# A change to a kernel

A Trainium2 kernel in Tile. Each change is traced through the code before it is run; then its result is given, and at the end why.

## The inputs

From the reference program:

~~~python
D_MODEL = 1024
BATCH = 1
SEQ = 512
DEPTH = 2
N_MIXERS = 2
N_HGRN_LAYERS = (DEPTH + 1) // 2
N_ATTN_LAYERS = DEPTH // 2
HGRN_EXPAND = 128
HGRN_HEADS = D_MODEL // HGRN_EXPAND
HGRN_HEAD_K = HGRN_EXPAND
HGRN_HEAD_V = D_MODEL // HGRN_HEADS
HGRN_CHUNK = 32
ATTN_HEAD_DIM = 64
ATTN_HEADS = D_MODEL // (2 * ATTN_HEAD_DIM)
ATTN_BLOCK = 128
ROPE_THETA = 10000.0
MOE_GROUPS = 4
MOE_EXPERTS_PER_GROUP = 8
MOE_EXPERTS = MOE_GROUPS * MOE_EXPERTS_PER_GROUP
MOE_TOP_K = 2
MOE_FF = D_MODEL // 2
MOE_BLOCK = 256
DEEPNORM_ALPHA = (2 * DEPTH) ** 0.25
DEEPNORM_BETA = (8 * DEPTH) ** -0.25
NORM_EPS = 1e-5
kernel_name = "hybrid_hgrn2_diffattn_hmoe_deepnorm"
_drawn_inputs = setup_inputs
def setup_inputs(seed: int = 0) -> dict:
    key = jax.random.key(seed)
    ks = jax.random.split(key, 24)
    D, F, E = D_MODEL, MOE_FF, MOE_EXPERTS
    nrm = lambda k, shape, s: jax.random.normal(k, shape, jnp.float32) * s
    hgrn_w_in = nrm(ks[6], (N_HGRN_LAYERS, D, 4 * D), D ** -0.5)
    hgrn_w_in = hgrn_w_in.at[:, :, 2 * D:3 * D].multiply(DEEPNORM_BETA)
    attn_w_in = nrm(ks[10], (N_ATTN_LAYERS, D, 3 * D), D ** -0.5)
    attn_w_in = attn_w_in.at[:, :, 2 * D:].multiply(DEEPNORM_BETA)
    return {
        "x": nrm(ks[0], (BATCH, SEQ, D), 1.0),
        "c": nrm(ks[1], (BATCH, D), 1.0),
        "ada_w": nrm(ks[2], (DEPTH, D, 6 * D), 0.5 * D ** -0.5),
        "ada_b": nrm(ks[3], (DEPTH, 6 * D), 0.02),
        "ln_g": 1.0 + nrm(ks[4], (DEPTH, 2, D), 0.02),
        "ln_b": nrm(ks[5], (DEPTH, 2, D), 0.02),
        "hgrn_w_in": hgrn_w_in,
        "hgrn_w_out": nrm(ks[7], (N_HGRN_LAYERS, D, D), DEEPNORM_BETA * D ** -0.5),
        "hgrn_lb": nrm(ks[8], (N_HGRN_LAYERS, HGRN_HEADS * HGRN_HEAD_K), 0.5),
        "hgrn_norm_w": 1.0 + nrm(ks[9], (N_HGRN_LAYERS, HGRN_HEAD_V), 0.02),
        "attn_w_in": attn_w_in,
        "attn_w_out": nrm(ks[11], (N_ATTN_LAYERS, D, D), DEEPNORM_BETA * D ** -0.5),
        "attn_lambda": nrm(ks[12], (N_ATTN_LAYERS, 4, ATTN_HEAD_DIM), 0.1),
        "attn_subln_w": 1.0 + nrm(ks[13], (N_ATTN_LAYERS, 2 * ATTN_HEAD_DIM), 0.02),
        "router_g_w": nrm(ks[14], (DEPTH, D, MOE_GROUPS), D ** -0.5),
        "router_g_b": nrm(ks[15], (DEPTH, MOE_GROUPS), 0.01),
        "router_e_w": nrm(ks[16], (DEPTH, D, E), D ** -0.5),
        "router_e_b": nrm(ks[17], (DEPTH, E), 0.01),
        "moe_w1": nrm(ks[18], (DEPTH, E, D, F), D ** -0.5),
        "moe_w3": nrm(ks[19], (DEPTH, E, D, F), D ** -0.5),
        "moe_w2": nrm(ks[20], (DEPTH, E, F, D), DEEPNORM_BETA * F ** -0.5),
    }
def setup_inputs(seed=0):
    import zlib
    import numpy as np
    out = dict(_drawn_inputs(seed))
    spreads = {}
    factors = {'ada_b': 4.767,
     'hgrn_norm_w': 146.846,
     'attn_lambda': 8.0,
     'attn_subln_w': 110.116,
     'router_g_b': 198.155,
     'router_e_b': 168.593}
    for name, (base, spread) in spreads.items():
        noise = np.random.default_rng([zlib.crc32(name.encode()), seed]).standard_normal(out[name].shape)
        drawn = base * np.exp(spread * noise) if base else spread * noise
        out[name] = __import__('jax').numpy.asarray(drawn.astype(out[name].dtype))
    for name, factor in factors.items():
        out[name] = (out[name] * factor).astype(out[name].dtype)
    return out
~~~

## The kernel

This version passes the check below. Parts that the changes do not touch are left out, as marked.

~~~python
import functools
import math
from contextlib import ExitStack
import concourse.bass as bass
import concourse.tile as tile
from concourse import mybir
from concourse._compat import with_exitstack
F32 = mybir.dt.float32
F32R = mybir.dt.float32r
BF16 = mybir.dt.bfloat16
I32 = mybir.dt.int32
U8 = mybir.dt.uint8
AF = mybir.ActivationFunctionType
OP = mybir.AluOpType
AX = mybir.AxisListType
PSUM = bass.MemoryType.PSUM
DRAM = bass.MemoryType.DRAM
D = 1024
S = 512
P = 128
NT = S // P
ND = D // P
FF = 512
NF = FF // P
NE = 32
NG = 4
NI = 39
NIP = 40
TINY = 16
BIG = 3.0e38
MAGIC = 12582912.0
ALPHA = 4.0 ** 0.25
EPS = 1e-5
BLOB = (2 * ND * FF + NF * D)
NH = 8
LAMBDA_INIT = 0.8 - 0.6 * math.exp(-0.3)
class Ctx:
    pass
def make_consts(K):
    nc, pool = K.nc, K.consts
    K.ones_f = pool.tile([P, P], F32, name="ones_f")
    nc.vector.memset(K.ones_f, 1.0)
    K.jp = pool.tile([P, P], I32, name="jp")
    nc.gpsimd.iota(K.jp, pattern=[[1, P]], base=0, channel_multiplier=-1)
    K.ident = pool.tile([P, P], F32, name="ident")
    nc.vector.tensor_scalar(K.ident, K.jp, 0.0, None, op0=OP.is_equal)
    K.before = pool.tile([P, P], BF16, name="before")
    nc.vector.tensor_scalar(K.before, K.jp, 0.0, None, op0=OP.is_gt)
    K.ones_b = pool.tile([P, P], BF16, name="ones_b")
    nc.vector.memset(K.ones_b, 1.0)
    K.iota_f = pool.tile([P, P], F32, name="iota_f")
    nc.gpsimd.iota(K.iota_f, pattern=[[1, P]], base=0, channel_multiplier=0,
                   allow_small_or_imprecise_dtypes=True)
    K.iota = pool.tile([P, 2], F32, name="iota_p")
    K.iota_p = K.iota[:, 0:1]
    nc.gpsimd.iota(K.iota_p, pattern=[[0, 1]], base=0, channel_multiplier=1,
                   allow_small_or_imprecise_dtypes=True)
    K.desc = pool.tile([P, NE], F32, name="desc")
    nc.gpsimd.iota(K.desc, pattern=[[-1, NE]], base=NE, channel_multiplier=0,
                   allow_small_or_imprecise_dtypes=True)
    K.tokm = pool.tile([P, 2, NT], F32, name="tokm")
    nc.gpsimd.iota(K.tokm, pattern=[[0, 2], [1, NT]], base=-8, channel_multiplier=0,
                   allow_small_or_imprecise_dtypes=True)
    K.spare = K.iota[:, 1:2]
    nc.vector.tensor_scalar(K.spare, K.iota_p, float(S), None, op0=OP.add)
def rsqrt(*args):
    drain(rsqrt_steps(*args))
def rsqrt_steps(K, pool, out, v, n, table=False):
    nc = K.nc
    t = pool.tile([P, n], F32, name="rs_t", bufs=2)
# ... lines 71 to 86 left out
def load_table(K, func):
    K.nc.scalar.activation(K.dummy[:, 1:2], K.dummy[:, 0:1], func)
def weave(main, *others):
    due = [0.0] * len(others)
    for n, _ in enumerate(main):
        for i, (g, rate, *start) in enumerate(others):
            due[i] += rate if n >= sum(start) else 0.0
            while due[i] >= 1.0:
                due[i] -= 1.0
                if next(g, "end") == "end":
                    due[i] = -1e9
def drain(*gens):
    for g in gens:
        for _ in g:
            pass
def alternate(*gens):
    live = list(gens)
    while live:
        for g in list(live):
            if next(g, "end") == "end":
                live.remove(g)
            else:
                yield
def drain_of(g):
    drain(g)
    return
    yield
def chain(*gens):
    for g in gens:
        yield from g
class Stream:
    def __init__(self, K, blocks, hi=None, lo=None):
        self.K, self.todo, self.ready = K, [(b, j) for b in blocks for j in range(4)], []
        self.hi, self.lo = hi, lo
        self.raws = []
    def fetch(self, n):
        while len(self.raws) < n and self.todo:
            blk, j = self.todo.pop(0)
            raw = self.K.stage.tile([P, 1024], F32, name="raw", bufs=12)
            self.K.nc.sync.dma_start(raw, blk[:, j * 1024:(j + 1) * 1024])
            self.raws.append((raw, j))
    def ahead(self, n):
        while len(self.ready) < n and (self.raws or self.todo):
            K, nc = self.K, self.K.nc
            self.fetch(1)
            raw, j = self.raws.pop(0)
            if self.hi is None:
                hi = K.wp.tile([P, 2, 512], F32R, name="w_hi", bufs=4)
                lo = K.wp.tile([P, 2, 512], F32R, name="w_lo", bufs=4)
            else:
                hi, lo = self.hi[:, 2 * j:2 * j + 2, :], self.lo[:, 2 * j:2 * j + 2, :]
            raw2 = raw.rearrange("p (k n) -> p k n", k=2)
            nc.scalar.activation(hi, raw2, AF.Copy)
            K.lo_eng.tensor_tensor(lo, raw2, hi.bitcast(F32), OP.subtract)
            self.ready.append((hi, lo))
    def take(self):
        self.ahead(3)
        return self.ready.pop(0)
def wout(K, l):
    K.wout = [Stream(K, [K.w_out[l][h]]) for h in range(2)]
    for w in K.wout:
        w.fetch(4)
    yield
    w = K.wout[0]
    w.hi, w.lo = (K.wp.tile([P, ND, 512], F32R, name=n) for n in ("hh", "hl"))
    for w in K.wout:
        for n in range(1, 5):
            w.ahead(n)
            yield
def proj(K, st, psum, hh, hl, rows, done, late=False):
    nc = K.nc
    ps = [psum.tile([P, 512], F32, name=f"pj{i}") for i in range(4)]
# ... lines 159 to 178 left out
def proj_rows(K, st, psum, hh, hl, done):
    nc = K.nc
    st.ahead(4)
    W = [st.ready.pop(0) for _ in range(4)]
    yield
    for t in range(NT):
        ps = psum.tile([P, 512], F32, name=f"pj{t}")
# ... lines 186 to 195 left out
def ada_half(K, l, s, pool):
    nc = K.nc
    acc = K.ap.tile([P, 512], F32, name="ada_acc", bufs=2)
    for j in range(4):
        w = K.stage.tile([P, 1024], F32, name="raw", bufs=12)
# ... lines 201 to 215 left out
def ada_cols_end(K, psum, tag, acc, l, v, h, out, plus):
    nc = K.nc
    s = 2 * v + h
    ps = psum.tile([P, 512], F32, name=tag)
    for c in range(4):
        nc.tensor.matmul(ps[:, c:c + 1], acc[:, c * P:(c + 1) * P], K.ones_f[:, 0:1], start=True, stop=True)
    nc.vector.scalar_tensor_tensor(out[:, 4 * h:4 * h + 4], ps[:, 0:4], plus,
                                   K.ada_bT[l][:, 4 * s:4 * s + 4], op0=OP.add, op1=OP.add)
def ada_cols_pe(K, psum, tag, l, v, h, out, plus):
    nc = K.nc
    s = 2 * v + h
    ps = psum.tile([P, 512], F32, name=tag)
    for j in range(4):
        w = K.stage.tile([P, 1024], F32, name="raw", bufs=12)
# ... lines 230 to 235 left out
    r = K.ap.tile([1, 512], F32, name="ada_b", bufs=2)
    nc.scalar.activation(r, ps[0:1, :], AF.Copy)
    ps = psum.tile([P, 512], F32, name=tag)
    for c in range(4):
        nc.tensor.matmul(ps[:, c:c + 1], r[:, c * P:(c + 1) * P], K.ones_f[0:1, 0:1], start=True, stop=True)
    nc.vector.scalar_tensor_tensor(out[:, 4 * h:4 * h + 4], ps[:, 0:4], plus,
                                   K.ada_bT[l][:, 4 * s:4 * s + 4], op0=OP.add, op1=OP.add)
    yield
def ada_row_end(K, psum, tag, acc, l, v, h, plus):
    nc = K.nc
    s = 2 * v + h
    b = K.ap.tile([1, 512], F32, name="ada_b", bufs=2)
    nc.sync.dma_start(b, K.ada_b[l:l + 1, s * 512:(s + 1) * 512])
    ps = psum.tile([P, 512], F32, name=tag)
    nc.tensor.matmul(ps[0:1, :], K.ones_f[:, 0:1], acc, start=True, stop=True)
    nc.vector.scalar_tensor_tensor(b, ps[0:1, :], plus, b, op0=OP.add, op1=OP.add)
    nc.gpsimd.dma_start(K.mod[l][v:v + 1, h * 512:(h + 1) * 512], b)
def ada(K, psum, tag, parts):
    last = None
    for i, (l, v, h, plus, out) in enumerate(parts):
        acc = yield from ada_half(K, l, 2 * v + h, l == 0 and i % 2)
        yield
        if last:
            last()
            yield
        if out is None:
            last = functools.partial(ada_row_end, K, psum, tag, acc, l, v, h, plus)
        else:
            last = functools.partial(ada_cols_end, K, psum, tag, acc, l, v, h, out, plus)
    last()
    yield
def hgrn(K, pool, psum, st, hh, hl, o):
    nc = K.nc
    lbv = pool.tile([P, 8 * 4], F32, name="lbv")
    nc.sync.dma_start(lbv[:, 0:8], K.hgrn_lb)
    e, r, lb, oml = (lbv[:, 8 * i:8 * i + 8] for i in range(4))
    z = pool.tile([P, 8], F32, name="lbz")
    nw = pool.tile([P, P], F32, name="nw")
    nc.sync.dma_start(nw, K.hgrn_norm.to_broadcast([P, P]))
    masks = pool.tile([P, 8, P], U8, name="masks")
    Ad = [pool.tile([P, 4, P], F32, name=f"Ad{i}") for i in range(2)]
    for a in Ad:
        nc.gpsimd.memset(a, 0.0)
    ss = pool.tile([P, NH, NT], F32, name="ss")
    rs = pool.tile([P, NH, NT], F32, name="rs")
    v, qfk = {}, {}
    def consts():
        nc.vector.tensor_tensor(z, e, e, OP.subtract)
        nc.scalar.activation(z, z, AF.Exp)
        nc.vector.reciprocal(r, z)
        nc.vector.tensor_tensor(z, z, r, OP.mult)
        nc.vector.tensor_tensor(lb, z, z, OP.subtract)
        nc.vector.tensor_scalar(oml, lb, -1.0, 1.0, op0=OP.mult, op1=OP.add)
        tmp = pool.tile([P, 512], F32, name="ada_acc", bufs=2).bitcast(I32)
        it, ip, xs, gt = (tmp[:, i * P:(i + 1) * P] for i in range(4))
        nc.gpsimd.iota(it, pattern=[[1, P]], base=0, channel_multiplier=0)
        nc.gpsimd.iota(ip, pattern=[[0, P]], base=0, channel_multiplier=1)
        nc.vector.tensor_tensor(xs, it, ip, OP.bitwise_xor)
        nc.vector.tensor_tensor(gt, it, ip, OP.is_gt)
        nc.vector.tensor_tensor(xs, xs, gt, OP.mult)
        for i in range(7):
            m = 1 << i
            nc.vector.tensor_scalar(gt, xs, float(2 * m), None, op0=OP.is_lt)
            nc.vector.scalar_tensor_tensor(masks[:, i, :], xs, float(m), gt, op0=OP.is_ge, op1=OP.mult)
        nc.vector.tensor_tensor(masks[:, 7, :], it, ip, OP.is_equal)
    def q_done(half):
        def f(i, ps):
            t = pool.tile([P, S], F32, name="q", bufs=6)
            nc.scalar.activation(t, ps, AF.Copy)
            qfk[4 * half + i] = [t]
        return f
    def z_done(half):
        def g(i, ps):
            h = 4 * half + i
            f = pool.tile([P, S], F32, name="f", bufs=6)
            k = pool.tile([P, S], F32, name="k", bufs=6)
            nc.scalar.activation(f, ps, AF.Sigmoid)
            nc.scalar.activation(k, ps, AF.Sigmoid, scale=-1.0)
            nc.vector.scalar_tensor_tensor(f, k, lb[:, h:h + 1], f, op0=OP.mult, op1=OP.add)
            nc.vector.tensor_scalar(k, k, oml[:, h:h + 1], None, op0=OP.mult)
            qfk[h] += [f, k]
        return g
    def v_done(half):
        def g(t, ps):
            if t == 0:
                v[half] = pool.tile([P, NT, 512], F32, name="v")
            nc.scalar.activation(v[half][:, t, :], ps, AF.Copy)
        return g
    def scan(h):
        q, f, k = qfk[h]
        A = Ad[h % 2]
        def scores():
            return psum.tile([P, 4, P], F32, name="sc", bufs=2)
        sc = scores()
        for b in range(4):
            c = slice(b * P, (b + 1) * P)
            nc.tensor.matmul(sc[:, b, :], k[:, c], q[:, c], start=True, stop=True)
        nc.vector.tensor_tensor(q, q, f, OP.mult)
        nc.vector.copy_predicated(A, masks[:, 7, None, :].to_broadcast([P, 4, P]), sc)
        yield
        F = f
        Ao = pool.tile([P, 6, P], F32, name="Ao", bufs=2)
        for i in range(9):
            m = 1 << i
            nb = S // (2 * m)
            sc = scores()
            if i < 7:
                n = P // (2 * m)
                qv = q.rearrange("p (b n w m) -> p b n w m", b=4, n=n, w=2)
                for b in range(4):
                    nc.tensor.matmul(sc[:, b, 0:64], k[:, b * P:(b + 1) * P], qv[:, b, :, 1, :],
                                     start=True, stop=True)
            elif i == 7:
                for b in range(2):
                    nc.tensor.matmul(sc[:, b, :], k[:, 2 * b * P:(2 * b + 1) * P],
                                     q[:, (2 * b + 1) * P:(2 * b + 2) * P], start=True, stop=True)
            else:
                for s in range(2):
                    nc.tensor.matmul(sc[:, 2 * s:2 * s + 2, :], k[:, s * P:(s + 1) * P], q[:, 2 * P:4 * P],
                                     start=True, stop=True)
            if i < 8:
                Fv = F.rearrange("p (b w) -> p b w", w=2)
                qw = q.rearrange("p (b w m) -> p b w m", b=nb, w=2)
                kw = k.rearrange("p (b w m) -> p b w m", b=nb, w=2)
                nc.vector.tensor_tensor(qw[:, :, 1, :], qw[:, :, 1, :],
                                        Fv[:, :, 0:1].to_broadcast([P, nb, m]), OP.mult)
                nc.vector.tensor_tensor(kw[:, :, 0, :], kw[:, :, 0, :],
                                        Fv[:, :, 1:2].to_broadcast([P, nb, m]), OP.mult)
                if i < 7:
                    F2 = pool.tile([P, nb], F32, name=f"F{i}", bufs=2)
                    nc.vector.tensor_tensor(F2, Fv[:, :, 0], Fv[:, :, 1], OP.mult)
                    F = F2
            if i < 7:
                mk = masks[:, i, :].rearrange("p (n w m) -> p n w m", n=n, w=2)[:, None, :, 1, :]
                ov = A.rearrange("p b (n w m) -> p b n w m", n=n, w=2)[:, :, :, 1, :]
                nc.vector.copy_predicated(ov, mk.to_broadcast([P, 4, n, m]),
                                          sc[:, :, 0:64].rearrange("p b (n m) -> p b n m", n=n))
            elif i == 7:
                nc.scalar.activation(Ao[:, 0:2, :], sc[:, 0:2, :], AF.Copy)
            else:
                nc.scalar.activation(Ao[:, 2:6, :], sc, AF.Copy)
            yield
        off = {(0, 1): 0, (2, 3): 1, (0, 2): 2, (0, 3): 3, (1, 2): 4, (1, 3): 5}
        po = psum.tile([P, NT, P], F32, name="po")
        vh, vc = v[h // 4], slice((h % 4) * P, (h % 4 + 1) * P)
        for t in range(NT):
            for s in range(t + 1):
                a = A[:, t, :] if s == t else Ao[:, off[s, t], :]
                nc.tensor.matmul(po[:, t, :], a, vh[:, s, vc], start=(s == 0), stop=(s == t))
        nc.vector.tensor_copy(o[:, :, h * P:(h + 1) * P], po)
        sq = pool.tile([P, P], F32, name="sq")
        for t in range(NT):
            nc.scalar.activation(sq, po[:, t, :], AF.Square, accum_out=ss[:, h, t:t + 1])
        yield
    def scans(half):
        for p in range(2):
            h = 4 * half + 2 * p
            yield from alternate(scan(h), scan(h + 1))
    def g_done(half):
        def f(t, ps):
            g = pool.tile([P, 512], F32, name="ada_acc", bufs=2)
            c = slice(half * 512, half * 512 + 512)
            nc.scalar.activation(g, ps, AF.Sigmoid)
            nc.vector.tensor_tensor(g, g, ps, OP.mult)
            nc.vector.tensor_tensor(o[:, t, c], o[:, t, c], g, OP.mult)
        return f
    def finish(h0, n, table=False):
        hs = slice(h0, h0 + n)
        sv, rv = (x[:, hs, :].rearrange("p h t -> p (h t)") for x in (ss, rs))
        nc.vector.tensor_scalar(sv, sv, 1.0 / P, EPS, op0=OP.mult, op1=OP.add)
        rsqrt(K, pool, rv, sv, n * NT, table)
        yield
        for t in range(NT):
            for h in range(h0, h0 + n):
                c = slice(h * P, (h + 1) * P)
                nc.vector.scalar_tensor_tensor(o[:, t, c], o[:, t, c], rs[:, h, t:t + 1], nw,
                                               op0=OP.mult, op1=OP.mult)
            yield
    def block(rows, done, late=False):
        return proj(K, st, psum, hh, hl, rows, done, late)
    mod = ada(K, psum, "ada", [(0, i, h, float(i == 4), None) for i in (2, 4, 3, 5) for h in range(2)]
              + [(1, i, h, float(i), K.h1s[1] if i else K.h1b[1]) for i in (0, 1) for h in range(2)])
    b0 = block(False, q_done(0))
    consts()
    yield b0
    weave(chain(b0, block(False, z_done(0)), block(True, v_done(0))), (mod, 0.75))
    attn_consts(K)
    s = chain(scans(0), scans(1))
    K.lo_eng = nc.gpsimd
    weave(chain(block(False, q_done(1), True), block(False, z_done(1))), (s, 1.2), (mod, 0.4))
    f0 = finish(0, 4)
    weave(chain(block(True, v_done(1)), block(True, g_done(0))), (s, 1.55), (f0, 0.4, 8), (mod, 0.5))
    K.lo_eng = nc.vector
    drain(s)
    K.wsteps = wout(K, 0)
    weave(chain(proj_rows(K, st, psum, hh, hl, g_done(1))), (finish(4, 4), 1.0), (mod, 1.0))
    drain(mod)
    next(K.wsteps)
    load_table(K, AF.Sqrt)
def attn_consts(K):
    nc, pool = K.nc, K.consts
    t = K.stage.tile([P, 1024], F32, name="raw", bufs=12)
    lp, pr = (t[:, i * 256:i * 256 + 256].rearrange("p (a b) -> p a b", a=4) for i in range(2))
    nc.sync.dma_start(lp.rearrange("p a b -> p (a b)"), K.attn_lambda.to_broadcast([P, 256]))
    nc.vector.tensor_tensor(pr[:, 0:2, :], lp[:, 0:4:2, :], lp[:, 1:4:2, :], OP.mult)
    ls = pool.tile([P, 2], F32, name="ls")
    nc.vector.tensor_reduce(ls, pr[:, 0:2, :], AX.X, OP.add)
    nc.scalar.activation(ls, ls, AF.Exp)
    nlam = pool.tile([P, 1], F32, name="nlam")
    nc.vector.tensor_scalar(nlam, ls[:, 0:1], LAMBDA_INIT, None, op0=OP.add)
    nc.vector.tensor_tensor(nlam, ls[:, 1:2], nlam, OP.subtract)
    wn = pool.tile([P, P], F32, name="wn")
    nc.sync.dma_start(wn, K.attn_subln.to_broadcast([P, P]))
    nc.vector.tensor_scalar(wn, wn, 1.0 - LAMBDA_INIT, None, op0=OP.mult)
    cos = pool.tile([P, NT, 32], F32, name="cos")
    sin = pool.tile([P, NT, 32], F32, name="sin")
    nc.sync.dma_start(cos, K.rope[0])
    nc.sync.dma_start(sin, K.rope[1])
    ident_b = pool.tile([P, P], BF16, name="ident_b")
    nc.vector.tensor_copy(ident_b, K.ident)
    causal = pool.tile([P, P], BF16, name="causal")
    nc.vector.tensor_scalar(causal, K.jp, 0.0, -1e30, op0=OP.is_gt, op1=OP.mult)
    K.attn = nlam, wn, cos, sin, ident_b, causal
def attention(K, pool, psum, st, hh, hl, o):
    nc = K.nc
    nlam, wn, cos, sin, ident_b, causal = K.attn
    ss, rs = ([K.wp.tile([P, NT, 4], F32, name=f"{n}{i}") for i in range(2)] for n in ("ss", "rs"))
    v = [pool.tile([P, NT, 512], F32, name=f"v{i}") for i in range(2)]
    T, due = {}, []
    def qk_done(name, half):
        def f(t, ps):
            if t == 0:
                T[name, half] = pool.tile([P, 4, S], F32, name=name, bufs=2)
            dst = T[name, half]
            pv = ps.rearrange("p (m w d) -> p m w d", m=8, w=2)
            tt = K.stage.tile([P, 1024], F32, name="raw", bufs=12)
            ta, tb = (tt[:, 512 * j:512 * j + 512].rearrange("p (m w d) -> p m w d", m=8, w=2) for j in range(2))
            for x, f in ((ta, cos), (tb, sin)):
                nc.vector.tensor_tensor(x, pv, f[:, t, None, None, :].to_broadcast([P, 8, 2, 32]), OP.mult)
            for w in range(2):
                nc.gpsimd.tensor_tensor(ta[:, :, w, :], ta[:, :, w, :], tb[:, :, 1 - w, :],
                                        OP.add if w else OP.subtract)
            tf = tt[:, 0:512]
            def turn():
                tr = psum.tile([P, 4, P], F32, name="tr")
                for h in range(4):
                    nc.tensor.transpose(tr[:, h, :], tf[:, h * P:(h + 1) * P], K.ident)
                nc.scalar.activation(dst[:, :, t * P:(t + 1) * P], tr, AF.Copy)
            K.later.append(turn)
        return f
    def v_done(half):
        def f(t, ps):
            nc.scalar.activation(v[half][:, t, :], ps, AF.Copy)
        return f
    def heads(half, units, tags, after):
        qT, kT = T["qT", half], T["kT", half]
        U = {}
        def score(u):
            h, t = units[u]
            names = tags(u)
            n = (t + 1) * P
            sc = []
            for m in range(2):
                r = slice(64 * m, 64 * m + 64)
                x = psum.tile([P, S], F32, name=names[(2 * u + m) % len(names)])
                nc.tensor.matmul(x[:, 0:n], qT[r, h, t * P:n], kT[r, h, 0:n], start=True, stop=False)
                nc.tensor.matmul(x[:, t * P:n], ident_b, causal, start=False, stop=True)
                sc.append(x)
            U[u] = (h, t, n, sc)
        def probs(u):
            h, t, n, sc = U[u]
            z = pool.tile([P, 10], F32, name="st", bufs=4)
            mx, nm, l, c, cc = (z[:, 2 * j:2 * j + 2] for j in range(5))
            p = K.stage.tile([P, 1024], F32, name="raw", bufs=12).rearrange("p (m n) -> p m n", m=2)
            for m in range(2):
                nc.vector.tensor_reduce(mx[:, m:m + 1], sc[m][:, 0:n], AX.X, OP.max)
            nc.vector.tensor_scalar(nm, mx, -0.125, None, op0=OP.mult)
            for m in range(2):
                nc.scalar.activation(p[:, m, 0:n], sc[m][:, 0:n], AF.Exp, bias=nm[:, m:m + 1], scale=0.125,
                                     accum_out=l[:, m:m + 1])
            U[u] = (h, t, n, p, l, c, cc)
        def mix(u):
            h, t, n, p, l, c, cc = U[u]
            nc.vector.reciprocal(c, l)
            nc.vector.scalar_tensor_tensor(cc[:, 0:1], c[:, 1:2], nlam, l[:, 0:1], op0=OP.mult, op1=OP.mult)
            nc.vector.scalar_tensor_tensor(p[:, 0, 0:n], p[:, 1, 0:n], cc[:, 0:1], p[:, 0, 0:n],
                                           op0=OP.mult, op1=OP.add)
            tr = psum.tile([P, 4, P], F32, name="tr")
            for s in range(t + 1):
                nc.tensor.transpose(tr[:, s, :], p[:, 0, s * P:(s + 1) * P], K.ident)
            aT = pool.tile([P, 4, P], F32, name="aT", bufs=2)
            nc.scalar.activation(aT[:, 0:t + 1, :], tr[:, 0:t + 1, :], AF.Copy)
            U[u] = (h, t, c, aT)
        def av(u):
            h, t, c, aT = U.pop(u)
            po = psum.tile([P, S], F32, name="po")
            for s in range(t + 1):
                nc.tensor.matmul(po[:, 0:P], aT[:, s, :], v[half][:, s, h * P:(h + 1) * P],
                                 start=(s == 0), stop=(s == t))
            c0 = (4 * half + h) * P
            nc.scalar.activation(o[:, t, c0:c0 + P], po[:, 0:P], AF.Copy, scale=c[:, 0:1])
            sq = pool.tile([P, P], F32, name="sq")
            nc.scalar.activation(sq, po[:, 0:P], AF.Square, scale=c[:, 0:1], accum_out=ss[half][:, t, h:h + 1])
            if u in after:
                due.append(after[u])
        for u in range(len(units) + 3):
            if u < len(units):
                score(u)
            if 0 <= u - 2 < len(units):
                mix(u - 2)
            if u < len(units):
                probs(u)
            if 0 <= u - 3:
                av(u - 3)
            yield
    def finish(half, t0, n, table=False):
        sv, rv = (x[half][:, t0:t0 + n, :].rearrange("p t h -> p (t h)") for x in (ss, rs))
        nc.vector.tensor_scalar(sv, sv, 1.0 / P, EPS, op0=OP.mult, op1=OP.add)
        yield from rsqrt_steps(K, K.wp, rv, sv, 4 * n, table)
        yield
        for t in range(t0, t0 + n):
            for h in range(4):
                c = slice((4 * half + h) * P, (4 * half + h + 1) * P)
                nc.vector.scalar_tensor_tensor(o[:, t, c], o[:, t, c], rs[half][:, t, h:h + 1], wn,
                                               op0=OP.mult, op1=OP.mult)
            yield
    def finishing(n):
        for _ in range(n):
            while not due:
                yield
            yield from due.pop(0)
    def turning(steps):
        for _ in steps:
            for turn in K.later[0:2]:
                turn()
            del K.later[0:2]
            yield
    def block(done):
        return proj(K, st, psum, hh, hl, True, done)
    mod = ada(K, psum, "po", [(1, i, h, float(i == 4), None) for i in (2, 4, 3, 5) for h in range(2)])
    K.scratch = Ctx()
    K.scratch.lng, K.scratch.lnb = (v[1].rearrange("p t n -> p (t n)")[:, j * D:(j + 1) * D] for j in range(2))
    yield proj_rows(K, st, psum, hh, hl, qk_done("qT", 0))
    weave(chain(block(qk_done("kT", 0)), block(v_done(0))), (mod, 0.6), (K.rows, 0.3))
    drain(K.rows)
    s0 = heads(0, [(h, t) for h in range(4) for t in range(NT)], lambda u: ["sc0", "sc1"], {15: finish(0, 0, 4)})
    K.lo_eng = nc.gpsimd
    weave(chain(block(qk_done("qT", 1)), block(qk_done("kT", 1))), (s0, 0.6), (mod, 0.7))
    drain(s0)
    drain(mod)
    s1 = heads(1, [(h, t) for t in range(NT) for h in range(4)],
               lambda u: ["sc0", "sc1"] + ([f"pj{i}" for i in range(4)] if u >= 8 else []),
               {4 * t + 3: finish(1, t, 1) for t in range(NT - 1)})
    f, w = finishing(NT), wout(K, 1)
    weave(turning(proj_rows(K, st, psum, hh, hl, v_done(1))), (s1, 0.9), (f, 1.0))
    weave(s1, (w, 0.8), (f, 1.0))
    load_table(K, AF.Sqrt)
    drain(f)
    K.wsteps = chain(w, finish(1, NT - 1, 1, True))
def row_bcast(K, pool, name, src, t=None):
    t = pool.tile([P, D], F32, name=name) if t is None else t
    K.nc.sync.dma_start(t, src.to_broadcast([P, D]))
    return t
def moments(K, pool, r, bufs=2):
    nc = K.nc
    bs = pool.tile([P, 2, 6], F32, name="bs", bufs=2)
    for h in range(2):
        nc.vector.bn_stats(bs[:, h, :], r[:, h * 512:(h + 1) * 512])
    mv = pool.tile([P, 4], F32, name="mv", bufs=bufs)
    nc.vector.bn_aggr(mv[:, 0:2], bs.rearrange("p a b -> p (a b)"))
    nc.vector.tensor_scalar(mv[:, 1:2], mv[:, 1:2], EPS, None, op0=OP.add)
    return mv
def norm_stats(K, pool, r):
    mv = moments(K, pool, r)
    rsqrt(K, pool, mv[:, 2:3], mv[:, 1:2], 1, True)
    return mv
def first_expert(K, pool, lg, br):
    nc = K.nc
    f = pool.tile([1, 80], F32, name="first_f")
# ... lines 615 to 625 left out
def mix_out(K, l, o, xsrc, ln_g, ln_b, wr, br, lg, h2d, xd, first):
    nc, tc = K.nc, K.tc
    with tc.tile_pool(name=f"mo{l}", bufs=1) as pool, tc.tile_pool(name=f"mop{l}", bufs=1, space=PSUM) as psum:
        g1, A1, B1 = (row_bcast(K, pool, n, K.mod[l][i:i + 1, :]) for n, i in (("g1", 2), ("A1", 4), ("B1", 3)))
        lng = row_bcast(K, pool, "lng", ln_g[l, 0:1, :])
        lnb = row_bcast(K, pool, "lnb", ln_b[l, 0:1, :])
        h2 = K.stage.tile([P, D], F32, name="raw", bufs=12)
# ... lines 633 to 638 left out
        lg_ps = psum.tile([P, NT, 64], F32, name="lg_ps")
        O, H = {}, {}
        def transposes(t):
            oh = pool.tile([P, ND, P], F32R, name="oh", bufs=2)
            ol = pool.tile([P, ND, P], F32R, name="ol", bufs=2)
            for half in range(2):
                tp = psum.tile([P, 4, P], F32, name="otp", bufs=2)
                for j in range(4):
                    k = half * 4 + j
                    nc.tensor.transpose(tp[:, j, :], o[:, t, k * P:(k + 1) * P], K.ident)
                c = slice(half * 4, half * 4 + 4)
                nc.scalar.activation(oh[:, c, :], tp, AF.Copy)
                nc.vector.tensor_tensor(ol[:, c, :], tp, oh[:, c, :].bitcast(F32), OP.subtract)
            O[t] = (oh, ol)
        def product(t):
            oh, ol = O.pop(t)
            xt, r = (K.stage.tile([P, D], F32, name="raw", bufs=12) for _ in range(2))
            nc.sync.dma_start(xt, xsrc[t * P:(t + 1) * P, :])
            for h in range(2):
                y = psum.tile([P, 512], F32, name=f"oy{h}")
                W = K.wout[h].ready
# ... lines 660 to 668 left out
        def norm(t, r, xt):
            mv = norm_stats(K, pool, r)
            h2 = K.stage.tile([P, D], F32, name="raw", bufs=12)
            for h in range(2):
                c = slice(h * 512, (h + 1) * 512)
                nc.vector.scalar_tensor_tensor(h2[:, c], r[:, c], mv[:, 0:1], A1[:, c], op0=OP.subtract, op1=OP.mult)
                nc.vector.scalar_tensor_tensor(h2[:, c], h2[:, c], mv[:, 2:3], B1[:, c], op0=OP.mult, op1=OP.add)
            nc.gpsimd.dma_start(h2d[t * P:(t + 1) * P, :], h2)
            nc.vector.scalar_tensor_tensor(mv[:, 3:4], mv[:, 0:1], -1.0, mv[:, 2:3], op0=OP.mult, op1=OP.mult)
            H[t] = h2
            return mv
        def rows(t, r, xt, mv):
            nc.scalar.activation(xt, r, AF.Identity, bias=mv[:, 3:4], scale=mv[:, 2:3])
            nc.gpsimd.tensor_tensor(xt, xt, lng, OP.mult)
            nc.gpsimd.tensor_tensor(xt, xt, lnb, OP.add)
            nc.gpsimd.dma_start(xd[t * P:(t + 1) * P, :], xt)
        def logits(t):
            h2 = H.pop(t)
            hT = pool.tile([P, ND, P], F32, name="hT")
            for half in range(2):
                tp = psum.tile([P, 4, P], F32, name="otp", bufs=2)
# ... lines 690 to 698 left out
        K.lo_eng = nc.vector
# ... lines 700 to 702 left out
        for t in range(NT):
# ... lines 704 to 710 left out
            if t == 2:
                nc.tensor.matmul(lg_ps[:, 0, 40:41], K.ones_f[0:1, :], K.first_f, start=True, stop=True)
                nc.vector.tensor_copy(K.firsts, lg_ps[:, 0, 40:41])
            mv = norm(t, r, xt)
# ... lines 715 to 721 left out
def moe_route(K, T, l, lg, mp, yp, rp, early, found, work):
    nc = K.nc
    def tile_(shape, name, dt=F32, tag=None):
        return mp.tile(shape, dt, name=name, tag=tag or f"r_{name}")
    G = lg[:, :, 0:NG]
    isfirst = tile_([P, NE], "isfirst")
    S1 = [P, NT]
    rt_ps = rp.tile([P, 512], F32, name="rt_ps")
# ... lines 730 to 733 left out
    def onehot(src, n, m, eq, cand, cm, out):
        nc.vector.tensor_reduce(m, src, AX.X, OP.max)
        nc.vector.tensor_tensor(eq, src, m[:, :, None].to_broadcast([P, NT, n]), OP.is_equal)
        nc.vector.tensor_tensor(cand, eq, K.desc[:, None, NE - n:].to_broadcast([P, NT, n]), OP.mult)
        nc.vector.tensor_reduce(cm, cand, AX.X, OP.max)
        nc.vector.tensor_tensor(out, cand, cm[:, :, None].to_broadcast([P, NT, n]), OP.is_equal)
# ... lines 740 to 743 left out
    fold = mp.tile([P, D], F32, name="fold")
# ... lines 745 to 749 left out
    M = tile_([P, 2, NT, NE], "M")
# ... lines 751 to 756 left out
    nc.vector.tensor_scalar(isfirst, K.desc, K.firsts, None, op0=OP.is_equal)
    for t in range(NT):
        nc.tensor.matmul(cnt_ps, K.ones_b, M12[:, t, :], start=(t == 0), stop=(t == NT - 1))
    nc.tensor.matmul(rc_ps, K.before, M12, start=True, stop=False)
    for t in range(1, NT):
        nc.tensor.matmul(rc_ps[:, t:, :], K.ones_b, M12[:, 0:NT - t, :], start=False, stop=(t == NT - 1))
    NA = 2 * NT
    nbv, ibase, iend, notfirst = (tile_([P, NE], n) for n in ("nbv", "ibase", "iend", "notfirst"))
# ... lines 765 to 770 left out
    A = tile_([P, NA, NIP], "A")
    B = yp.tile([P, NA, P], BF16, name="B", tag="yo0")
    TF = yp.tile([P, NA, 5, NIP], BF16, name="TF", tag="yo1")
# ... lines 774 to 792 left out
    def fill(s):
        if s == 1:
            v.tensor_scalar(q, q, MAGIC, MAGIC, op0=OP.add, op1=OP.subtract)
        elif s == 2:
            v.scalar_tensor_tensor(slot.rearrange("p (k t) -> p k t", k=2), q, -128.0, rb[:, 0],
                                   op0=OP.mult, op1=OP.add)
        elif s == 4:
            v.tensor_tensor(sc[4], nbv, isfirst, OP.mult)
        elif s == 8:
            v.tensor_reduce(n1, sc[4], AX.X, OP.max)
        else:
            v.tensor_reduce(sg, dg, AX.X, OP.add)
# ... lines 805 to 822 left out
    def field(i, f):
        v.tensor_tensor(TF[:, :, i, :], A, f[:, :, None].to_broadcast([P, NA, NIP]), OP.mult)
# ... lines 825 to 844 left out
    v.tensor_scalar(T.idx_t, tok, K.spare, None, op0=OP.min)
    found()
    nc.tensor.matmul(tt_ps, tt, K.ident[:, 0:NIP + 8], start=True, stop=True)
    w = wt.rearrange(flat)
    for i in range(3):
# ... lines 850 to 861 left out
    v.tensor_scalar(own, ibase, K.iota_p, None, op0=OP.is_le)
    v.scalar_tensor_tensor(own, iend, K.iota_p, own, op0=OP.is_gt, op1=OP.mult)
# ... lines 864 to 868 left out
    for j, (at, out) in enumerate(((160, T.small), (208, T.rows))):
        sm_ps = rt_ps[0:1, at:at + NIP + 8]
        nc.tensor.matmul(sm_ps, small[:, j:j + 1], K.ident[:, 0:NIP + 8], start=True, stop=True)
        v.tensor_copy(out, sm_ps)
    v.tensor_copy(T.w, tab_ps[:, 2, :])
    next(work), next(work), next(work)
    return known
class MoeWeights:
    n1, n = 8, 12
    def __init__(self, K, blob):
        self.K, self.blob = K, blob
    def first(self):
        self.raw = [self.K.stage.tile([P, 1024], F32, name="raw", bufs=12) for _ in range(self.n)]
        e = self.K.nc.sync.value_load(self.K.first_i, min_val=0, max_val=NE - 1)
        self.fetch(e, None, range(self.n))
    def fetch(self, e, more, chunks):
        for j in chunks:
            src = self.blob[bass.ds(e, 1), :, j * 1024:(j + 1) * 1024].rearrange("o p n -> (o p) n")
            if more is None:
                self.K.nc.sync.dma_start(self.raw[j], src)
            else:
                self.K.nc.sync.dma_start(self.raw[j], src, cond=(more == 1))
def moe(K, l, W, lg, h2d, xd, g2):
    nc, tc = K.nc, K.tc
    NC1, NCH = W.n1, W.n
    raw, fetch = W.raw, W.fetch
    T = Ctx()
    with tc.tile_pool(name=f"my{l}", bufs=1) as yp, tc.tile_pool(name=f"mr{l}", bufs=1) as rp, tc.tile_pool(name=f"mx{l}", bufs=1) as mp, \
            tc.tile_pool(name=f"mxp{l}", bufs=1, space=PSUM) as pp:
        T.tab = rp.tile([3, NIP + 8], I32, name="tab")
        T.small = rp.tile([1, NIP + 8], I32, name="small_i")
        T.rows = rp.tile([1, NIP + 8], I32, name="rows_i")
        T.n = rp.tile([1, 1], I32, name="nitems")
        T.idx_t = rp.tile([P, NIP], I32, name="idx_t")
        T.w = rp.tile([P, NIP], F32, name="w_it")
        wh = [mp.tile([P, 1024], F32R, name=f"wh{j}") for j in range(NCH)]
        wl = [mp.tile([P, 1024], F32R, name=f"wl{j}") for j in range(NCH)]
        xg = [mp.tile([P, D], F32, name=f"xg{j}") for j in range(2)]
        for x in xg:
            nc.gpsimd.memset(x, 0.0)
        cur = mp.tile([P, 2], I32, name="cur")
        xh = [mp.tile([P, ND, P], F32R, name=f"xh{j}") for j in range(2)]
        xl = [mp.tile([P, ND, P], F32R, name=f"xl{j}") for j in range(2)]
        s = mp.tile([P, FF], F32, name="s")
        g = mp.tile([P, FF], F32, name="g")
        gh = mp.tile([P, NF, P], F32R, name="gh")
        gl = mp.tile([P, NF, P], F32R, name="gl")
        tp = [pp.tile([P, 4, P], F32, name=f"tp{j}") for j in range(2)]
        a1 = pp.tile([P, FF], F32, name="a1")
        a3 = pp.tile([P, FF], F32, name="a3")
        pg = pp.tile([P, NF, P], F32, name="pg")
        y = [pp.tile([P, 512], F32, name=f"y{h}") for h in range(2)]
        def load(r, i, hi):
            return nc.sync.value_load(T.tab[r:r + 1, i:i + 1], min_val=0, max_val=hi)
        def split(chunks, pool=lambda j: j % 3 == 2):
            for j in chunks:
                nc.scalar.activation(wh[j], raw[j], AF.Copy)
                (nc.gpsimd if pool(j) else nc.vector).tensor_tensor(wl[j], raw[j], wh[j].bitcast(F32), OP.subtract)
        EN = mybir.EngineType
        PE, ACT, DVE, POOL = [EN.PE], EN.Activation, EN.DVE, [EN.Pool]
        acts = [ACT, DVE, EN.SP, EN.Pool]
        @functools.cache
        def small(i, engines):
            return nc.values_load(T.small[:, i:i + 1], engines=list(engines), min_val=0, max_val=1)
        @functools.cache
        def new(i):
            return (nc.values_load(T.tab[1:2, i:i + 1], engines=acts, min_val=0, max_val=1), load(0, i, NE - 1),
                    load(2, i, 1))
        def part(sm, move, sizes=(P, 64)):
            if len(sizes) == 1:
                return move(sizes[0])
            with tc.If(sm == len(sizes) - 1) as c:
                move(sizes[-1])
            with c.Else():
                part(sm, move, sizes[:-1])
        @functools.cache
        def rows(i):
            src = cur[0:1, 1:2] if i is None else T.rows[:, i:i + 1]
            return nc.values_load(src, engines=POOL, min_val=0, max_val=2)
        def gather_rows(i, n):
            nc.gpsimd.indirect_dma_start(
                out=xg[i % 2][0:n, :], out_offset=None, in_=h2d,
                in_offset=bass.IndirectOffsetOnAxis(ap=T.idx_t[0:n, i:i + 1], axis=0),
                bounds_check=S - 1, oob_is_err=False)
        def gather(i):
            part(rows(i), lambda n: gather_rows(i, n), (P, 64, TINY))
        def turn(i):
            h, lo = xh[i % 2], xl[i % 2]
            for half in range(2):
                for j in range(4):
                    k = half * 4 + j
                    nc.tensor.transpose(tp[half][:, j, :], xg[i % 2][:, k * P:(k + 1) * P], K.ident)
                c = slice(half * 4, half * 4 + 4)
                nc.scalar.activation(h[:, c, :], tp[half], AF.Copy)
                nc.vector.tensor_tensor(lo[:, c, :], tp[half], h[:, c, :].bitcast(F32), OP.subtract)
        def prep(i):
            h, lo = xh[i % 2], xl[i % 2]
            turn(i)
            with tc.If(small(i, (DVE,)) == 1):
                nc.vector.tensor_copy(h[:, :, 64:P], lo[:, :, 0:64])
        def product(sm, out, x, xlo, ks):
            def once(x, w, first=False, last=False):
                for n, k in enumerate(ks):
                    for a, c in out:
                        nc.tensor.matmul(a, x[:, n, :], w[k][:, c:c + 512], start=(first and n == 0),
                                         stop=(last and n == len(ks) - 1))
            once(x, wh, first=True)
            with ExitStack() if sm is None else tc.If(sm == 0):
                once(xlo, wh)
            once(x, wl, last=True)
        def fold(parts):
            for u, a in zip(fs, parts):
                nc.scalar.activation(u, a[64:P, :], AF.Copy)
            for u, a in zip(fs, parts):
                nc.vector.tensor_tensor(a[0:64, :], a[0:64, :], u, OP.add)
        def hidden(i):
            product(small(i, (EN.PE,)), ((a1, 0), (a3, FF)), xh[i % 2], xl[i % 2], range(ND))
        def gate(i):
            with tc.If(small(i, (ACT, DVE)) == 1):
                fold((a1, a3))
            nc.scalar.activation(s, a1, AF.Silu)
            nc.vector.scalar_tensor_tensor(g, s, T.w[:, i:i + 1], a3, op0=OP.mult, op1=OP.mult)
        def gate_t(i):
            for c in range(NF):
                nc.tensor.transpose(pg[:, c, :], g[:, c * P:(c + 1) * P], K.ident)
            nc.scalar.activation(gh, pg, AF.Copy)
            nc.vector.tensor_tensor(gl, pg, gh.bitcast(F32), OP.subtract)
        def down():
            product(None, ((y[0], 0), (y[1], 512)), gh, gl, range(NC1, NCH))
        def put(i, r, idx):
            o = yo[i % 2]
            for h in range(2):
                c = slice(h * 512, (h + 1) * 512)
                nc.vector.tensor_tensor(o[:, c], y[h], g2[:, c], OP.mult)
            part(rows(r), lambda n: nc.gpsimd.indirect_dma_start(
                out=xd, out_offset=bass.IndirectOffsetOnAxis(ap=idx[0:n, :], axis=0),
                in_=o[0:n, :], in_offset=None, bounds_check=S + P - 1, oob_is_err=True, compute_op=OP.add),
                (P, 64, TINY))
        first, second = range(0, NC1), range(NC1, NCH)
        def early():
            return load(0, 0, NE - 1), load(2, 0, 1)
        def found():
            gather_rows(0, P)
        split(range(0, 5), lambda j: True)
        e1, m1 = moe_route(K, T, l, lg, rp, yp, pp, early, found,
                           (split([j], lambda j: j > 9) for j in range(5, NCH)))
        fold_t = rp.tile([P, D], F32, name="fold")
        fs = [fold_t[0:64, j * 512:(j + 1) * 512] for j in range(2)]
        yo = [yp.tile([P, D], F32, name=f"yo{j}") for j in range(2)]
# ... lines 1018 to 1054 left out
def kernel_body(ctx, tc, x, cT, ada_w, ada_b, ada_bT, ln_g, ln_b, ln_gT, ln_bT, hgrn_w_in, hgrn_w_out,
# ... lines 1056 to 1059 left out
    K = Ctx()
    K.nc, K.tc = nc, tc
    K.ada_w, K.ada_b = ada_w, ada_b
    K.hgrn_lb, K.hgrn_norm = hgrn_lb, hgrn_norm
    K.attn_lambda, K.attn_subln, K.rope = attn_lambda, attn_subln, rope
    K.w_out = [hgrn_w_out, attn_w_out]
    K.later = []
    K.lo_eng = nc.vector
    K.consts = ctx.enter_context(tc.tile_pool(name="consts", bufs=1))
    K.stage = ctx.enter_context(tc.tile_pool(name="stage", bufs=1))
    dram = ctx.enter_context(tc.tile_pool(name="dram", bufs=1, space=DRAM))
    c = K.consts.tile([P, ND], F32, name="c")
    nc.sync.dma_start(c, cT)
    K.ada_bT = [K.consts.tile([P, 48], F32, name=f"ada_bT{l}") for l in range(2)]
    for l in range(2):
        nc.sync.dma_start(K.ada_bT[l], ada_bT[l])
    K.dummy = K.consts.tile([P, 2], F32, name="dummy")
    nc.vector.memset(K.dummy, 0.0)
    make_consts(K)
    K.cond = K.consts.tile([P, ND], F32, name="cond")
    nc.scalar.activation(K.cond, c, AF.Sigmoid)
    nc.vector.tensor_tensor(K.cond, K.cond, c, OP.mult)
    wr = [K.consts.tile([P, ND, 36], F32, name="wr") for l in range(2)]
    br = [K.consts.tile([P, 36], F32, name="br") for l in range(2)]
    first = K.consts.tile([P, 3], F32, name="first")
    K.first_f, K.first_i, K.firsts = first[0:1, 0:1], first[0:1, 1:2].bitcast(I32), first[:, 2:3]
    K.h1s = [K.consts.tile([P, ND], F32, name=f"h1s{l}") for l in range(2)]
    K.h1b = [K.consts.tile([P, ND], F32, name=f"h1b{l}") for l in range(2)]
    g2 = [K.consts.tile([P, D], F32, name="g2") for l in range(2)]
    gT = K.consts.tile([P, 2, ND], F32, name="gT")
    nc.sync.dma_start(gT[:, 0, :], ln_gT)
    nc.sync.dma_start(gT[:, 1, :], ln_bT)
    lg = [K.consts.tile([P, NT, 36], F32, name="lg") for l in range(2)]
    K.mod = [dram.tile([6, D], F32, name=f"mod{l}") for l in range(2)]
    xd = [dram.tile([S + P, D], F32, name=f"xd{l}") for l in range(2)]
    x1d = dram.tile([S, D], F32, name="x1d")
    h2d = [dram.tile([S, D], F32, name=f"h2d{l}") for l in range(2)]
    def fill0(psum, st, hh, hl, o, b0):
        a, b = K.h1s[0], K.h1b[0]
        def turn(k):
            tp = psum.tile([P, S], F32, name="sc", bufs=2)
            for t in range(NT):
                nc.tensor.transpose(tp[:, t * P:(t + 1) * P], o[:, t, k * P:(k + 1) * P], K.ident)
            h = K.ap.tile([P, S], F32, name="ada_acc", bufs=2)
            nc.scalar.activation(h, tp, AF.Identity, bias=b[:, k:k + 1], scale=a[:, k:k + 1])
            nc.scalar.activation(hh[:, k, :], h, AF.Copy)
            nc.vector.tensor_tensor(hl[:, k, :], h, hh[:, k, :].bitcast(F32), OP.subtract)
        for half in range(2):
# ... lines 1108 to 1112 left out
            for k in range(4 * half, 4 * half + 4):
                turn(k)
                if half == 0 and k:
                    next(b0), next(b0)
            yield
    def fill1(psum, st, hh, hl, o, b0):
        with tc.tile_pool(name="xin1", bufs=1) as xp:
# ... lines 1120 to 1127 left out
            R = {}
            def rows(t):
                r = K.stage.tile([P, D], F32, name="raw", bufs=12)
                nc.sync.dma_start(r, xd[0][t * P:(t + 1) * P, :])
                R[t] = r
            def stats(t):
                mv = norm_stats(K, xp, R[t])
                nc.vector.scalar_tensor_tensor(mv[:, 3:4], mv[:, 0:1], -1.0, mv[:, 2:3], op0=OP.mult, op1=OP.mult)
                R[t] = R[t], mv
            def norm(t):
                r, mv = R.pop(t)
                nc.scalar.activation(o[:, t, :], r, AF.Identity, bias=mv[:, 3:4], scale=mv[:, 2:3])
            def turn(t):
                c = slice(t * P, (t + 1) * P)
                for half in range(2):
                    tp = psum.tile([P, 4, P], F32, name=f"sc{half}")
                    h = K.ap.tile([P, 4, P], F32, name="aT", bufs=2)
# ... lines 1145 to 1161 left out
            norm(0)
            next(b0)
            stats(1)
            turn(0)
            norm(1)
            for t in range(NT):
                if t + 2 < NT:
                    stats(t + 2)
                next(b0)
                if t + 1 < NT:
                    turn(t + 1)
                if t + 2 < NT:
                    norm(t + 2)
                next(b0)
            drain(b0)
        lng = row_bcast(K, None, None, ln_g[0, 1:2, :], K.scratch.lng)
        lnb = row_bcast(K, None, None, ln_b[0, 1:2, :], K.scratch.lnb)
        def rows():
            for t in range(NT):
                x1 = K.stage.tile([P, D], F32, name="raw", bufs=12)
                nc.gpsimd.tensor_tensor(x1, o[:, t, :], lng, OP.mult)
                yield
                nc.gpsimd.tensor_tensor(x1, x1, lnb, OP.add)
                nc.gpsimd.dma_start(x1d[t * P:(t + 1) * P, :], x1)
                yield
        K.rows = rows()
    blocks = [[hgrn_w_in[i] for i in (0, 2, 4, 1, 3, 5, 6, 7)], [attn_w_in[i] for i in (0, 2, 4, 1, 3, 5)]]
    def layer(l):
        M = MoeWeights(K, blob[l])
        with tc.tile_pool(name=f"lp{l}", bufs=1) as lp, tc.tile_pool(name=f"wp{l}", bufs=1) as wp:
            K.wp = wp
            o = lp.tile([P, NT, D], F32, name="o")
            st = Stream(K, blocks[l])
            hh = wp.tile([P, ND, S], F32R, name="hh")
            hl = wp.tile([P, ND, S], F32R, name="hl")
            with tc.tile_pool(name=f"mix{l}", bufs=1) as pool, \
                    tc.tile_pool(name=f"mixp{l}", bufs=1, space=PSUM) as psum:
                K.ap = pool
                g = (attention if l else hgrn)(K, pool, psum, st, hh, hl, o)
                b0 = next(g)
                if l:
                    fill1(psum, st, hh, hl, o, b0)
                else:
                    drain(fill0(psum, st, hh, hl, o, b0))
                nc.sync.dma_start(wr[l], router_w[l])
                nc.sync.dma_start(br[l], router_b[l:l + 1, :].to_broadcast([P, 36]))
                drain(g)
                row_bcast(K, None, None, K.mod[l][5:6, :], g2[l])
            mix_out(K, l, o, x1d if l else x, ln_g, ln_b, wr[l], br[l], lg[l], h2d[l], xd[l], M.first)
        moe(K, l, M, lg[l], h2d[l], xd[l], g2[l])
    layer(0)
    layer(1)
    with tc.tile_pool(name="fin", bufs=1) as fp:
        load_table(K, AF.Sqrt)
        lng = row_bcast(K, None, None, ln_g[1, 1:2, :], K.stage.tile([P, D], F32, name="raw", bufs=12))
        lnb = row_bcast(K, None, None, ln_b[1, 1:2, :], K.stage.tile([P, D], F32, name="raw", bufs=12))
        R = [K.stage.tile([P, D], F32, name="raw", bufs=12) for _ in range(NT)]
        for t, r in enumerate(R):
            nc.sync.dma_start(r, xd[1][t * P:(t + 1) * P, :])
        M = [None] * NT
        def finish(t):
            r, mv = R[t], M[t]
            rsqrt(K, fp, mv[:, 2:3], mv[:, 1:2], 1, True)
            if t < NT // 2:
                nc.vector.scalar_tensor_tensor(mv[:, 3:4], mv[:, 0:1], -1.0, mv[:, 2:3], op0=OP.mult, op1=OP.mult)
                nc.scalar.activation(r, r, AF.Identity, bias=mv[:, 3:4], scale=mv[:, 2:3])
                nc.gpsimd.tensor_tensor(r, r, lng, OP.mult)
                nc.gpsimd.tensor_tensor(r, r, lnb, OP.add)
            else:
                nc.vector.scalar_tensor_tensor(r, r, mv[:, 0:1], lng, op0=OP.subtract, op1=OP.mult)
                nc.vector.scalar_tensor_tensor(r, r, mv[:, 2:3], lnb, op0=OP.mult, op1=OP.add)
                nc.sync.dma_start(out[t * P:(t + 1) * P, :], r)
# ... lines 1234 to 1243 left out
    def cols(w, n):
        return np.ascontiguousarray(
            w.reshape(ND, P, n, 512).transpose(2, 1, 0, 3).reshape(n, P, ND * 512))
# ... lines 1247 to 1279 left out
def kernel(**inputs):
# ... lines 1281 to 1284 left out
    from concourse.bass_utils import run_bass_kernel_spmd as _run
    nc = _bacc.Bacc("TRN2", target_bir_lowering=False, num_devices=1)
    arrays, args = {}, []
    for name, a in _arrange(inputs).items():
        arrays[f"in_{name}_dram"] = a
        args.append(nc.dram_tensor(f"in_{name}_dram", a.shape, _mybir.dt.from_np(a.dtype), kind="ExternalInput").ap())
    dt = _mybir.dt.from_np(_np.dtype("float32"))
    args.append(nc.dram_tensor("out_0_dram", (S, D), dt, kind="ExternalOutput").ap())
# ... lines 1293 to 1297 left out
~~~

## The check

Each version is built for the chip and then run in the instruction-level simulator with its race detector on. The run must end, and the outputs must be finite and agree with the reference within bounds. A version can fail by a data race, a semaphore race, a deadlock, NaN or inf, wrong values, a read of memory that it has not written, or a refusal by the build. The simulator fills memory that was never written with NaN and refuses most reads of bytes that still belong to an earlier tile. Tile gives a tile its slot at its first write; tiles of one tag take their slots in the order in which the code first writes them, while other ready work may be reordered; a deadlock over slots is found when the kernel is built.

## Change 1, to the kernel above

~~~diff
--- before.py
+++ after.py
@@ -393,7 +393,7 @@
             yield from alternate(scan(h), scan(h + 1))
     def g_done(half):
         def f(t, ps):
-            g = pool.tile([P, 512], F32, name="ada_acc", bufs=2)
+            g = K.stage.tile([P, 1024], F32, name="raw", bufs=12)[:, 0:512]
             c = slice(half * 512, half * 512 + 512)
             nc.scalar.activation(g, ps, AF.Sigmoid)
             nc.vector.tensor_tensor(g, g, ps, OP.mult)
@@ -418,13 +418,14 @@
     b0 = block(False, q_done(0))
     consts()
     yield b0
-    weave(chain(b0, block(False, z_done(0)), block(True, v_done(0))), (mod, 0.75))
-    attn_consts(K)
+    weave(chain(b0, block(False, z_done(0))), (mod, 0.75))
     s = chain(scans(0), scans(1))
     K.lo_eng = nc.gpsimd
-    weave(chain(block(False, q_done(1), True), block(False, z_done(1))), (s, 1.2), (mod, 0.4))
+    weave(block(True, v_done(0)), (s, 0.9), (mod, 0.5))
+    attn_consts(K)
+    weave(chain(block(False, q_done(1), True), block(False, z_done(1))), (s, 1.0), (mod, 0.4))
     f0 = finish(0, 4)
-    weave(chain(block(True, v_done(1)), block(True, g_done(0))), (s, 1.55), (f0, 0.4, 8), (mod, 0.5))
+    weave(chain(block(True, v_done(1)), block(True, g_done(0))), (s, 1.3), (f0, 0.4, 8), (mod, 0.5))
     K.lo_eng = nc.vector
     drain(s)
     K.wsteps = wout(K, 0)
~~~

### Trace

1. Hunks, in order.
 - `g_done`: `g` moves from tag `ada_acc` (pool, bufs=2) to `[:, 0:512]` of a `raw` tile (stage, bufs=12).
 - First weave: loses `block(True, v_done(0))`. `s` and `K.lo_eng = nc.gpsimd` now come before that block.
 - New weave: `block(True, v_done(0))` with `(s, 0.9)` and `(mod, 0.5)`.
 - `attn_consts(K)` moves after it; it takes one `raw` tile and tiles of `K.consts`.
 - The q/z weave drops `s` from 1.2 to 1.0, and the last weave from 1.55 to 1.3. These set when tags `v`, `q`, `f`, `k`, `sc`, `po` are touched.

2. Who writes `g`? The Sigmoid writes all of `[P, 512]`, then VectorE multiplies with `ps`, one PSUM input, then multiplies `o` with `g`. The half-used `raw` tile is never read past column 512. These readers follow at once, so the slot is released without any later tile. `g` closes.

3. Steps of `s`. `scan(h)` yields once after the diagonal scores, nine times in `for i in range(9)`, and once after `po`: 11. `alternate` makes 22 per pair. Pair (0,1) is steps 1-22, (2,3) is 23-44, (4,5) is 45-66, (6,7) is 67-88. The `po` step of the first head of a pair is its 21st: 21, 43, 65, 87.

4. Yields per `proj` block. The body is partly left out (lines 159 to 178). Printed facts: four `pj` tiles and four stream chunks per block. `fill0` calls `next(b0), next(b0)` after k=1, 2 and 3. Chunk 1 needs k=2 and k=3, so chunk 0 must cover the first four nexts: four yields per chunk fit, 16 per block. The rates fit too: 0.9·16 + 1.0·32 + 1.3·32 = 88. With 32 per block, the old rate 1.2 would reach step 45 at trip 38, before `z_done(1)` could supply `qfk[4]`, so 32 is excluded by the passing code. The count 16 is an inference.

5. Does a scan read `v[0]` before it is written in the new weave? 0.9·16 = 14.4, so 14 steps run. Trip 1 gives 0, trip 8 gives 7, trip 16 gives 14. Step 21 comes at trip 7 of the next weave, when `v_done(0)` has run for all four t. Closed by that count.

6. Does `scan(4)` find `q, f, k = qfk[h]`? The q/z weave adds 32 steps: 14 to 46. Step 45 runs after main trip 31, step 46 after trip 32. If `done(i)` goes with the last chunk's tile i, the z calls for heads 4 and 5 are at trips 29 and 30. The effect of `late` is in the omitted lines. Nothing printed gives a failure here.

7. Slots of `q` (bufs=6): heads 6 and 7 need heads 0 and 1 released. Their last q reads are steps 19 and 20, reached by trip 6 of the q/z weave; the q calls are near trip 15. `v` has one slot: `v[1]` needs steps 43 and 44, both issued before the last weave. No slot cycle shows.

8. Does a scan read `v[1]` too early? The last weave starts at 46 steps with rate 1.3. Trip 1: 47. Trip 8: 10.4, so 56. Trip 13: 16.9, so 62. Trip 14: 18.2, so 64. Trip 15: 19.5, so 65. Step 65 is `scan(4)`'s `po` step, with `vh = v[1]`. At t=3 it issues a matmul over `vh[:, 3, vc]`. After 15 yields of `block(True, v_done(1))`, tiles t=0, 1, 2 can have been handed to `v_done`; t=3 belongs to trip 16. The copy `nc.scalar.activation(v[half][:, t, :], ps, AF.Copy)` for t=3 is therefore coded after the read.

9. Did the old rates avoid this? 1.2·32 gives 38 steps; 27 more at 1.55 need trip 18, past the 16 trips of the v block. The new start of 46 removes that margin.

10. What does the early read meet? Dependencies follow code order, so Tile makes the later copy wait for the read, not the reverse. The single `v` slot was taken by `v[1]` at its t=0 write; its `[:, 3, :]` bytes still hold `v[0]`. The simulator refuses such a read.

11. Remaining places. `K.lo_eng = nc.gpsimd` earlier: `lo` is a subtract of SBUF operands, legal for GpSimd, which the Trainium skill bars from PSUM. `attn_consts` still precedes every use of `K.attn`, and its `raw` tile is written by the DMA first. `finish(0, 4)` begins after head 3's sums at step 44.

12. Weighing: the read of `v[1][:, 3, :]` one trip before its write is fixed by generator counts, independent of timing, given 16 yields with the result call on the last chunk. The remaining doubt is the omitted part of `proj`. The forecast is a refused read of bytes still holding another tile's data.

Verdict before the run: it reads memory that it has not written, or goes out of bounds (chance of passing: 20 in 100).

### Result

The version read memory that it had not written, or went out of bounds.

~~~text
RuntimeError: Attempt to read data for sbuf tensor v_2035 (id: 296) accessed memory that's potentially conflicting with
  - v_985 (line 321, id: 171)
~~~

## Trying a fix

Steps 8 and 10 found it: `v_2035` is the tile read, `v[1]`, and `v_985` the earlier tile, `v[0]`, in the single `v` slot. A repair must put step 65 after the last `v_done(1)` copy; the last weave's rate 1.3 alone decides that.

~~~diff
--- before.py
+++ after.py
@@ -426,5 +426,5 @@
     weave(chain(block(False, q_done(1), True), block(False, z_done(1))), (s, 1.0), (mod, 0.4))
     f0 = finish(0, 4)
-    weave(chain(block(True, v_done(1)), block(True, g_done(0))), (s, 1.3), (f0, 0.4, 8), (mod, 0.5))
+    weave(chain(block(True, v_done(1)), block(True, g_done(0))), (s, 1.1), (f0, 0.4, 8), (mod, 0.5))
     K.lo_eng = nc.vector
     drain(s)
~~~

From 46 steps, rate 1.1 gives 64 after trip 17 and 65 after trip 18, the trip at which the passing version read `v[1]`. The v block likely has 16 yields, so a copy after its last yield also precedes the read. The weave ends at 81; `drain(s)` issues the other seven steps before `finish(4, 4)`. `s` takes no `raw` tile, so that order stays. A hidden second fault is the main risk. Chance of passing: 85 in 100.

The patched version read memory that it had not written, or went out of bounds.

~~~text
RuntimeError: Attempt to read data for sbuf tensor v_2027 (id: 296) accessed memory that's potentially conflicting with
  - v_985 (line 321, id: 171)
~~~

### A second try, on top of the first

The first try fell short: the fault was rightly named, but the trip count was wrong. `v[1]` is still read early; only its label moved, from `v_2035` to `v_2027`. If labels count tiles and instructions, the eight missing are likely two `i == 8` steps, 63 and 64, with one `sc` tile, two matmuls and one copy each. Then 64 and 62 steps preceded `v[1]`, which fits a start at 48 and 13 finished trips: 48 + 16 and 48 + 14. So `v_done(1)` likely copies t=0 at trip 14 and t=3 at trip 17. From 48, step 65 is the 17th: rate 1.3 reaches it at trip 14 and 1.1 at trip 16, both early. The passing version starts at 40 and reaches it at trip 17. The rate must stay below 17/16; 0.8 gives trip 22.

~~~diff
--- before.py
+++ after.py
@@ -426,5 +426,5 @@
     weave(chain(block(False, q_done(1), True), block(False, z_done(1))), (s, 1.0), (mod, 0.4))
     f0 = finish(0, 4)
-    weave(chain(block(True, v_done(1)), block(True, g_done(0))), (s, 1.1), (f0, 0.4, 8), (mod, 0.5))
+    weave(chain(block(True, v_done(1)), block(True, g_done(0))), (s, 0.8), (f0, 0.4, 8), (mod, 0.5))
     K.lo_eng = nc.vector
     drain(s)
~~~

At 0.8, 16 trips issue 12 steps and 17 issue 13, so from 48 the weave stands at 61 when the t=3 copy is likely coded; step 65 follows at trip 22. That leaves five trips for an error in the count. More steps fall to `drain(s)`, still before `finish(4, 4)`, and they take no `raw` tile and no more space. A different fault hidden behind this read remains possible. Chance of passing: 86 in 100.

The patched version passed the check.

The pass confirms that holding `s` back in the last weave ends the early read; step 65 now follows the copies. This cures the fault, not run on a chip, and weaves fewer scan steps with the blocks: more fall to `drain(s)`. "The last weave's rate 1.3 alone decides that": the start set by the earlier weaves counts too. Start 48, copies at trips 14 and 17, and the bound 17/16 are guesses at left-out lines.

## Why change 1 failed

The deciding rule: a tile's bytes are its own only once a write to them has run. A read coded before that write has no write of its own tile to wait for, and in a slot used before it meets the earlier tile. That dependencies follow code order is Tile's; the refusal is the simulator's.

In the first kernel the first weave left `s` out, so `s` entered the q/z weave with no step issued and came to the last weave with fewer. Its rate of 1.55 then still left step 65 behind the copies. The change issues 14 steps earlier, by the trace's count, and its lower rates do not make up for that.

A chip, not run, would be harmed: the early product would take old `v[0]` values, because the copy is coded later and nothing makes the read wait for it.

The trace in hindsight. Step 8 decided it, with step 10 giving the slot's owner. The first try corrects the count: with 16 yields in every block and t=3 copied by trip 16, a rate of 1.1 would have put step 65 at trip 18, behind the copy, yet the read was refused again. So the 16 of steps 4, 5 and 8 cannot hold for every block. A later copy alone does not explain the refusal, since by the same count the first kernel, which passed, also reads at trip 18. The 46 of steps 6 and 8, the 38 and trip 18 of step 9 and the one trip of step 12 rest on that 16 and lose their ground. The second try's start of 48 fits all four runs, but so does a start of 49 with 12 finished trips; it stays an inference about the left-out part of `proj`, as does step 6's order of the z calls. The order that step 7 needs, steps 43 and 44 before the last weave, holds at 46 and at 48. The runs name no slice of `v[1]`, and the patched version does not show the exact trip of its last copy.

To carry over. When the rates or block order of interleaved generators change, count for each consumer step the trip at which it runs, and compare it with the trip that codes the last write to the bytes it reads, whatever the number of slots of the tag. Where the count rests on code that is not in view, keep a margin of several trips.
